# A change to a kernel

A Trainium2 kernel in raw Bass. Each change is traced through the code before it is run; then its result is given, and at the end why.

## The inputs

From the reference program:

~~~python
D_MODEL = 1024
BATCH = 1
SEQ = 1024
DEPTH = 1
DEC_BATCH = 8
DEC_SEQ = 8
PAST_LEN = 1024
PAGE_SIZE = 128
M_HEADS = 4
M_DK = 128
M_DV = 128
M_QK_WIDTH = M_HEADS * M_DK
M_WIDTH = M_HEADS * M_DV
MLSTM_CHUNK = 64
A_GROUPS = ((128, 1), (512, 4), (2048, 16))
A_HPG = 4
A_HD = 64
A_HEADS = len(A_GROUPS) * A_HPG
A_WIDTH = A_HEADS * A_HD
A_OUT_WIDTH = A_HPG * A_HD
A_BLOCK = 128
ROPE_THETA = 10000.0
D_FF = 2816
EPS = 1e-6
COL_SIZES = (M_QK_WIDTH, M_QK_WIDTH, M_WIDTH, M_HEADS, M_HEADS, M_WIDTH,
             A_WIDTH, A_WIDTH, A_WIDTH, D_MODEL, D_MODEL)
D_IN = sum(COL_SIZES)
kernel_name = "mlstm_dilated_swa_gated_macaron_step"
F32 = jnp.float32
_drawn_inputs = setup_inputs
def setup_inputs(seed: int = 0) -> dict:
    key = jax.random.key(seed)
    ks = jax.random.split(key, 32)
    def nrm(k, shape, scale):
        return jax.random.normal(k, shape, F32) * scale
    def gain(k, shape):
        return 1.0 + 0.02 * jax.random.normal(k, shape, F32)
    win_shape = lambda w: (DEPTH, DEC_BATCH, min(w, PAST_LEN), 2, A_HPG, A_HD)
    return {
        "x_prompt": nrm(ks[0], (BATCH, SEQ, D_MODEL), 1.0),
        "x_sample": nrm(ks[1], (DEC_BATCH, DEC_SEQ, D_MODEL), 1.0),
        "state_mlstm_C": nrm(ks[2], (DEPTH, DEC_BATCH, M_HEADS, M_DV, M_DK), 0.5),
        "state_mlstm_n": nrm(ks[3], (DEPTH, DEC_BATCH, M_HEADS, M_DK), 0.5),
        "state_mlstm_m": nrm(ks[4], (DEPTH, DEC_BATCH, M_HEADS), 1.0),
        "cache_win128_kv": nrm(ks[5], win_shape(A_GROUPS[0][0]), 1.0),
        "cache_win512_kv": nrm(ks[6], win_shape(A_GROUPS[1][0]), 1.0),
        "cache_win2048_kv": nrm(ks[7], win_shape(A_GROUPS[2][0]), 1.0),
        "g_ffn1": gain(ks[8], (DEPTH, D_MODEL)),
        "w1_gate": nrm(ks[9], (DEPTH, D_MODEL, D_FF), D_MODEL ** -0.5),
        "w1_up": nrm(ks[10], (DEPTH, D_MODEL, D_FF), D_MODEL ** -0.5),
        "w1_down": nrm(ks[11], (DEPTH, D_FF, D_MODEL), D_FF ** -0.5),
        "g_mix": gain(ks[12], (DEPTH, D_MODEL)),
        "w_in": nrm(ks[13], (DEPTH, D_MODEL, D_IN), D_MODEL ** -0.5),
        "b_igate": nrm(ks[14], (DEPTH, M_HEADS), 0.1),
        "b_fgate": 3.0 + 3.0 * jax.random.uniform(ks[15], (DEPTH, M_HEADS), F32),
        "g_mhead": gain(ks[16], (DEPTH, M_WIDTH)),
        "w_up_m": nrm(ks[17], (DEPTH, M_WIDTH, D_MODEL), M_WIDTH ** -0.5),
        "w_up_a": nrm(ks[18], (DEPTH, A_OUT_WIDTH, D_MODEL), A_OUT_WIDTH ** -0.5),
        "w_out": nrm(ks[19], (DEPTH, D_MODEL, D_MODEL), D_MODEL ** -0.5),
        "g_ffn2": gain(ks[20], (DEPTH, D_MODEL)),
        "w2_gate": nrm(ks[21], (DEPTH, D_MODEL, D_FF), D_MODEL ** -0.5),
        "w2_up": nrm(ks[22], (DEPTH, D_MODEL, D_FF), D_MODEL ** -0.5),
        "w2_down": nrm(ks[23], (DEPTH, D_FF, D_MODEL), D_FF ** -0.5),
        "g_final": gain(ks[24], (D_MODEL,)),
    }
def setup_inputs(seed=0):
    import zlib
    import numpy as np
    out = dict(_drawn_inputs(seed))
    spreads = {}
    factors = {'g_ffn1': 4.366,
     'g_mhead': 48.738,
     'g_ffn2': 7.614,
     'g_final': 8.134,
     'cache_win128_kv': 8.0,
     'cache_win512_kv': 8.0,
     'cache_win2048_kv': 8.0,
     'w_up_a': 4.216}
    for name, (base, spread) in spreads.items():
        noise = np.random.default_rng([zlib.crc32(name.encode()), seed]).standard_normal(out[name].shape)
        drawn = base * np.exp(spread * noise) if base else spread * noise
        out[name] = jnp.asarray(drawn.astype(out[name].dtype))
    for name, factor in factors.items():
        out[name] = (out[name] * factor).astype(out[name].dtype)
    return out
~~~

## The kernel

This version passes the check below. Parts that the changes do not touch are left out, as marked.

~~~python
from contextlib import ExitStack
import numpy as np
import concourse.bass as bass
from concourse import mybir
F32 = mybir.dt.float32
F32R = mybir.dt.float32r
BF16 = mybir.dt.bfloat16
ALU = mybir.AluOpType
ACT = mybir.ActivationFunctionType
AX = mybir.AxisListType
P = 128
D = 1024
KT = D // P
SEQ, NB, T = 1024, 8, 8
SAMP = NB * T
TOK = SEQ + SAMP
F = 2816
FFN_ITERS = F // (2 * P)
CHUNKS = ((0, 384), (384, 384), (768, TOK - 768))
NC = len(CHUNKS)
H = 4
DK = 128
HD = 64
G = 3
NBLK = SEQ // P
# ... lines 26 to 36 left out
PU_UP = PU_F + 20 * NC
PU_FFN2 = PU_UP + KT * NC
AU_IF = 24 * FFN_ITERS
AU_V = AU_IF + NC
AU_OUT = AU_V + 5 * 9
AU_FFN2 = AU_OUT + KT * NC
AU_END = AU_FFN2 + 24 * FFN_ITERS
def v_unit(s, t):
    return AU_IF + 9 * s + t + (NC if s else 0)
def sums_bank(h, c):
    return 0 if h < H - 1 else 4 + c
# ... lines 48 to 51 left out
C_ONES, C_ID, C_G, C_GM, C_EPS, C_ONE, C_BI, C_BF, C_MS, C_N = 0, 128, 256, 288, 292, 293, 294, 295, 296, 297
M_CAUSAL, M_SAMPLE, M_BLOCK, M_N = 0, 128, 192, 200
A_BAND, A_PAIR, A_ID, A_SAMP, A_N = 0, 256, 384, 512, 512 + 1176
SROW = H * T
KEYS_S = 128 + 512 + 512 + 24
SC_WIDTH = (152, 512, 512)
SC_KEY = (0, 152, 664)
# ... lines 59 to 64 left out
    return out
UNITS = attention_units()
NU = len(UNITS)
# ... lines 68 to 74 stand in the diff
    zqko = dram("zqko", (12, P, TOK))
    zgate = dram("zgate", (16, P, TOK))
    qr = dram("qr", (G, 2, P, TOK))
    x_kept = dram("x_kept", (P, KT, TOK))
    vm = dram("vm", (TOK, H, DK + 1))
# ... lines 80 to 83 left out
    o_att = dram("o_att", (SEQ, G, H, HD + 2))
    ctx = ExitStack()
    with ctx:
        at = [16512]
        def place(name, shape, dt=F32, offset=None):
            size = int(np.prod(shape[1:])) * (2 if dt == BF16 else 4)
            size = -(-size // 32) * 32
            o = at[0] if offset is None else offset
            t = nc.alloc_sbuf_tensor_at(name, shape, dt, offset=o)
            if offset is None:
                at[0] += size
            return t
        def overlay(base):
            o = [base]
            def put(name, shape, dt=F32):
                t = place(name, shape, dt, o[0])
                o[0] += -(-int(np.prod(shape[1:])) * (2 if dt == BF16 else 4) // 32) * 32
                assert o[0] <= 229344, (name, o[0])
# ... lines 102 to 107 stand in the diff
        con = place("con", [P, C_N])
        idb = place("idb", [P, P], BF16)
        MIX = at[0]
        h_hi = place("h_hi", [P, KT, TOK], F32R)
        h_lo = place("h_lo", [P, KT, TOK], F32R)
        ACTS = at[0]
        act_hi = place("act_hi", [P, 2, TOK], F32R)
        act_lo = place("act_lo", [P, 2, TOK], F32R)
        TEMP = at[0]
        put = overlay(TEMP)
# ... lines 118 to 120 left out
        put = overlay(TEMP)
        stage = put("stage", [P, 2, 2, 384])
        svm = put("svm", [P, 2, 2, DK + 1])
        sva = put("sva", [P, 2, H, HD + 1])
        at[0] = TEMP + 10496
        silu = place("silu", [P, 2, 384])
        zif_s = place("zif_s", [8, NC, 384], F32, TEMP)
        assert at[0] <= 229344
        at[0] = TEMP + 10496 + 3072
# ... lines 130 to 134 left out
        assert at[0] <= 229344
        put = overlay(ACTS)
        cost = put("cost", [P, TOK])
        sint = put("sint", [P, TOK])
        W32 = P + T
# ... lines 140 to 152 left out
        put = overlay(MIX)
        qT, kT, nM, nm, v1, Wd, qw, hn, oT, Cs = ([] for _ in range(10))
        for s in range(2):
# ... lines 156 to 160 left out
            Cs.append(put(f"Cs{s}", [P, NB, DK + 1]))
        ss = put("ss", [P, TOK])
        Cp = put("Cp", [P, 2, DK + 1])
        kw = put("kw", [P, 2, DK])
        Pm = put("Pm", [P, 2, P])
        vex = put("vex", [SAMP, NB, DK + 1])
# ... lines 167 to 171 left out
        put = overlay(16512)
        aqk = put("aqk", [HD, 2, 2, H, SEQ])
        aq, ak = aqk[:, :, 0], aqk[:, :, 1]
        av = put("av", [P, 2, NBLK, H * (HD + 1)])
# ... lines 176 to 179 left out
        put = overlay(MIX)
        kc = [put("kc0", [P, 2, 1152])]
        vc = [put("vc0", [P, 9, H * (HD + 1)])]
        sqs = put("sqs", [P, G, 2, SAMP])
        sks = put("sks", [P, G, 2, SAMP])
        vnw = put("vnw", [G * T, NB, H * (HD + 1)])
        smk = put("smk", [SROW, KEYS_S])
        soT = put("soT", [HD, H, NB, T])
        kc += [put(f"kc{i}", [P, 2, 1152]) for i in (1, 2)]
        vc += [put("vc1", [P, 9, H * (HD + 1)])]
        put = overlay(16512)
        spx = put("spx", [SROW, 2, KEYS_S])
        sqb = put("sqb", [P, G, 2, NB, SROW])
        spt = put("spt", [P, 10, SROW])
        smb = put("smb", [SROW, KEYS_S], BF16)
# ... lines 195 to 202 left out
        put = overlay(ACTS)
        mx_hi = [put("mx_hi0", [P, 6, 384], F32R)]
        mx_lo = [put("mx_lo0", [P, 6, 384], F32R)]
# ... lines 206 to 212 stand in the diff
        bank = lambda b, w: ps[:, b, 0:w]
        sem = lambda name: ctx.enter_context(nc.semaphore(name))
        acc_free = sem("acc_free")
# ... lines 216 to 221 left out
        att_in = [sem(f"att_in{i}") for i in range(2)]
# ... lines 223 to 243 left out
        head_in = [sem(f"head_in{i}") for i in range(2)]
        late_in = [sem(f"late_in{i}") for i in range(2)]
        x_saved = sem("x_saved")
# ... lines 247 to 252 stand in the diff
        hi_split = sem("hi_split")
        hm_out = sem("hm_out")
        hn_ready = sem("hn_ready")
# ... lines 256 to 285 left out
        rs_read = sem("rs_read")
        rs_ready = sem("rs_ready")
        rstd_ready = sem("rstd_ready")
        s_const = sem("s_const")
# ... lines 290 to 307 left out
        sqb_ready = sem("sqb_ready")
# ... lines 309 to 331 left out
        def _(sp):
# ... lines 333 to 349 left out
            for j in range(3):
                slab_behind(S_F + j, j)
                a, w = CHUNKS[j]
                sp.dma_start(x_kept[:, :, a:a + w], x[:, :, a:a + w]).then_inc(x_saved, 16)
# ... lines 354 to 358 left out
            def load_keys(g):
                s = g % 2
                for half in range(2):
                    for dst, src in ((aq, qr), (ak, kr_out)):
                        sp.dma_start(dst[32 * half:32 * half + 32, s],
                                     src[g, half, :, 0:SEQ].rearrange("(h p) t -> p h t", h=H)).then_inc(att_in[s], 16)
# ... lines 365 to 376 left out
            sp.dma_start(gcol[0:SAMP, 8, :], rows[2, :, SEQ:TOK].rearrange("h p -> p h"), allow_slow_non_contiguous=True).then_inc(mix_const, 16)
            def load_head(h):
                s = h % 2
                for dst, src in ((nM[s][:], rows[0, h].unsqueeze(0).to_broadcast([P, TOK])),
                                 (kT[s][:], zqko[4 + h]), (qT[s][:], zqko[h]),
                                 (nm[s][:], rows[1, h].unsqueeze(0).to_broadcast([P, TOK])),
                                 (v1[s][:, 0:8], vm[0:SEQ, h].rearrange("(n p) e -> p n e", p=P)),
                                 (v1[s][0:SAMP, 8], vm[SEQ:TOK, h])):
# ... lines 385 to 387 left out
                for dst, src in ((Cs[s][:], state_in[h]), (oT[s][:], zqko[8 + h])):
                    sp.dma_start(dst, src).then_inc(late_in[s], 16)
# ... lines 390 to 402 stand in the diff
            load_keys(1)
            load_values(1)
            load_head(1)
            load_late(1)
            last_of = [max(u for u, x_ in enumerate(UNITS) if x_[0] == g) for g in range(G)]
            def store_outputs(u):
                g, blk, h0, nh, nk = UNITS[u]
                sp.wait_ge(o_ready, u + 1)
                o = o_att[:, g, h0:h0 + nh, :]
                src = ao[:, u % 2, 0:nh]
                if g == 0:
                    sp.dma_start(o[blk * P:(blk + 1) * P], src).then_inc(o_stored[u % 2], 16)
                elif g == 1:
                    r, qb = blk // 2, blk % 2
                    o = o.rearrange("(q p r) h e -> r q p h e", p=P, r=4)
                    sp.dma_start(o[r, qb], src).then_inc(o_stored[u % 2], 16)
                else:
                    sp.dma_start(o.rearrange("(i u) h e -> u i h e", u=8)[blk], src).then_inc(o_stored[u % 2], 16)
                if u == last_of[0]:
                    load_keys(2)
                    load_values(2)
# ... lines 424 to 431 left out
            def load_sample():
                load_keys_s(0)
                for half in range(2):
                    for r in range(2):
                        for dst, src in ((sqs, qr), (sks, kr_out)):
                            for g in range(G):
                                sp.dma_start(dst[64 * r + 32 * half:64 * r + 32 * half + 32, g],
                                             src[g, half, :, SEQ:TOK].rearrange("(p r d) t -> r d p t", p=2, r=2)[r]).then_inc(s_const, 16)
# ... lines 440 to 445 stand in the diff
                    sp.wait_ge(cp_ready, 8 * h)
                    sp.dma_start(c_out[h - 1], Cp[:, 0]).then_inc(cp_out, 16)
                    sp.wait_ge(hn_ready, 9 * h)
                    sp.wait_ge(cs_ready, 8 * h)
                    sp.dma_start(cs_out[h - 1], Cs[(h - 1) % 2][:]).then_inc(cs_outd, 16)
                    if h + 1 < H:
# ... lines 452 to 460 stand in the diff
                        sp.wait_ge(cs_outd, 16 * h)
                        load_late(h + 1)
                    else:
                        sp.wait_ge(cs_outd, 16 * h)
                        sp.dma_start(smk[:], amasks[0:SROW, A_SAMP:A_N]).then_inc(s_const, 16)
# ... lines 466 to 470 left out
            sp.dma_start(mix[H - 1], ss[:]).then_inc(hm_out, 16)
# ... lines 472 to 474 left out
            for s in range(2):
                sp.wait_ge(o_stored[s], 16 * len(UNITS[s::2]))
# ... lines 477 to 505 left out
            for h in range(H):
                sp.dma_start(mix[4 + h // 2, 64 * (h % 2):64 * (h % 2) + 64, SEQ:TOK],
# ... lines 508 to 511 left out
            for c in range(NC):
                a, w = CHUNKS[c]
                for d in range(KT):
                    n = KT * c + d
                    if n >= 2:
                        sp.wait_ge(sg_read, n - 1)
                    sp.dma_start(sgate[:, n % 2, :, 0:w],
# ... lines 519 to 528 stand in the diff
                for j in range(3):
                    slab_behind(3 * i + j, j)
            for c in range(NC):
                a, w = CHUNKS[c]
                for k in range(KT):
                    q = KT * c + k
# ... lines 535 to 550 left out
        def _(pe):
# ... lines 552 to 560 left out
            def norm_sums(n, c):
# ... lines 562 to 564 left out
                for k in range(KT):
                    q = 24 * n + 8 * c + k
                    pe.wait_ge(sq_ready, q + 1)
                    pe.matmul(bank(SUM_BANK[c], w), ones, sq[:, q % 2, 0:w], start=(k == 0), stop=(k == KT - 1)).then_inc(sq_free, 1)
# ... lines 569 to 571 left out
            def pair_unit(j, c, unit, par):
                a, w = CHUNKS[c]
                pe.wait_ge(pair_free, unit + 1)
                for half, full in ((0, gate_full), (1, up_full)):
                    products(bank(2 * par + half, w), lambda k: (
                        whi[:, j, (8 * half + k) * P:(8 * half + k + 1) * P],
                        wlo[:, j, (8 * half + k) * P:(8 * half + k + 1) * P],
                        h_hi[:, k, a:a + w], h_lo[:, k, a:a + w]), KT).then_inc(full, 1)
# ... lines 580 to 613 left out
            for s in range(5):
                j = (S_V + s) % 3
                pe.wait_ge(slab_ready, S_V + s + 1)
                for t in range(9):
# ... lines 618 to 622 left out
                    products(bank(4 + v % 4, 256), lambda k: (h_hi[:, k, a:a + P], h_lo[:, k, a:a + P],
                                                              whi[:, j, k * 256:(k + 1) * 256],
                                                              wlo[:, j, k * 256:(k + 1) * 256]), KT).then_inc(acc_full, 1)
# ... lines 626 to 629 left out
                if s == 0:
                    for c, (a, w) in enumerate(CHUNKS):
                        v = if_unit(c)
                        pe.wait_ge(acc_free, v + 1)
                        products(bank(4 + v % 4, w), lambda k: (
                            whi[:, S_IF % 3, k * 256:k * 256 + P], wlo[:, S_IF % 3, k * 256:k * 256 + P],
                            h_hi[:, k, a:a + w], h_lo[:, k, a:a + w]), KT).then_inc(acc_full, 1)
# ... lines 637 to 656 left out
            def scores(w):
                h, c, n, tok = where(w)
                s = h % 2
                if c == 0:
                    pe.wait_ge(head_in[s], HEAD_IN * (h // 2 + 1))
                if w == 0:
                    pe.wait_ge(pair_free, PU_UP + 2)
                    pe.wait_ge(acc_free, 4 + AU_OUT)
                else:
                    pe.wait_ge(kw_ready, w)
                    pe.wait_ge(pm_ready, w)
                if h > 0 and 3 <= c <= 5:
                    pe.wait_ge(rs_read, 3 * (h - 1) + c - 2)
                pe.transpose(ps[0:n, 0, 0:P], kT[s][:, tok], ident)
                pe.matmul(ps[0:n, 1, 0:n], kT[s][:, tok], qT[s][:, tok], start=True, stop=True).then_inc(ts_full, 1)
# ... lines 672 to 700 left out
            def states(w):
# ... lines 702 to 704 left out
                if c < 8:
# ... lines 706 to 708 left out
                    pe.matmul(ps[:, 3, 0:DK + 1], kw[:, w % 2, :], v1[s][:, c, :], start=True, stop=True).then_inc(cu_full, 1)
                else:
                    pe.wait_ge(cp_ready, 8 * h + 8)
                    for q in range(NB):
# ... lines 713 to 716 left out
                        pe.matmul(ps[:, 3 - q % 2, 0:DK + 1], kw[0:SAMP, w % 2, :], vex[:, q, :],
                                  start=True, stop=True).then_inc(su_full, 1)
            def norm_head(h, c):
# ... lines 720 to 723 left out
                else:
                    pe.wait_ge(p_ready, NU)
                    pe.wait_ge(pt_ready, NU)
                pe.matmul(bank(sums_bank(h, c), w), ones, ss[:, a:a + w], start=True, stop=True).then_inc(ss_full, 1)
# ... lines 728 to 734 left out
            def att_scores(u):
                g, blk, h0, nh, nk = UNITS[u]
                s = g % 2
                if u == 0:
                    pe.wait_ge(amb_ready, 1)
                if u == 0 or UNITS[u - 1][0] != g:
                    pe.wait_ge(att_in[s], ATT_IN[g])
                if u >= 2:
                    pe.wait_ge(p_ready, u - 1)
                b = 4 + u % 2
                mask = (amb[:, 256:384] if g == 2 else amb[:, 256 - 128 * nk:256])
                pe.matmul(ps[:, b, :], idb[:], mask.unsqueeze(1).to_broadcast([P, nh, nk * P]), start=True, stop=False)
                for i in range(nh):
                    q = tokens(aq[:, s, h0 + i, :], g, blk)
                    k = tokens(ak[:, s, h0 + i, :], g, blk - (nk - 1), nk)
                    mm = pe.matmul(ps[:, b, i * nk * P:(i + 1) * nk * P], q, k, start=False, stop=(i == nh - 1))
                mm.then_inc(as_full, 1)
            def att_turn(u):
                pe.wait_ge(p_ready, u + 1)
                if u >= 1:
                    pe.wait_ge(pt_ready, u)
                for i in range(4):
                    mm = pe.transpose(ps[:, 6, i * P:(i + 1) * P], ap_[:, u % 2, i * P:(i + 1) * P], ident)
                mm.then_inc(pt_full, 1)
            def att_values(u):
                g, blk, h0, nh, nk = UNITS[u]
# ... lines 761 to 766 stand in the diff
                        mm = pe.matmul(ps[:, 7, i * (HD + 1):(i + 1) * (HD + 1)],
# ... lines 768 to 791 stand in the diff
                norm_head(H - 1, c)
            def s_scores(b):
                if b == 0:
                    pe.wait_ge(sqb_ready, 1)
                    pe.wait_ge(o_ready, NU)
# ... lines 797 to 800 left out
                pe.wait_ge(s_const, S_CONST)
                pe.wait_ge(s_in[b % 3], 16 * (b // 3 + 1))
                for i, wd in enumerate(SC_WIDTH):
                    pe.matmul(ps[0:SROW, i, 0:wd], idb[0:SROW, 0:SROW], smb[:, SC_KEY[i]:SC_KEY[i] + wd], start=True, stop=False)
                for p in range(2):
                    last = p == 1
                    pe.matmul(ps[0:SROW, 0, 0:128], sqb[:, 0, p, b, :], kc[b % 3][:, p, 0:128], start=False, stop=False)
                    for g in range(G):
                        pe.matmul(ps[0:SROW, 0, 128 + T * g:128 + T * g + T], sqb[:, g, p, b, :],
                                  sks[:, g, p, T * b:T * b + T], start=False, stop=(last and g == G - 1))
                    pe.matmul(ps[0:SROW, 1, :], sqb[:, 1, p, b, :], kc[b % 3][:, p, 128:640], start=False, stop=last)
                    mm = pe.matmul(ps[0:SROW, 2, :], sqb[:, 2, p, b, :], kc[b % 3][:, p, 640:1152], start=False, stop=last)
                mm.then_inc(ss2_full, 1)
            def s_turn(b):
# ... lines 815 to 820 left out
                pe.transpose(ps[0:G * T, 3, 9 * SROW:10 * SROW], spx[:, b % 2, 128:152], ident[0:SROW, 0:SROW]).then_inc(st_full, 1)
            def s_values(b):
                if b == 0:
                    pe.wait_ge(rs_read, 3 * H)
# ... lines 825 to 830 left out
                pe.matmul(ps[0:SROW, 4, 0:H * (HD + 1)], spt[0:G * T, 9, :], vnw[:, b, :], start=False, stop=True).then_inc(sv_full, 1)
            def s_out_turn(b):
# ... lines 833 to 835 left out
                for h in range(H):
                    mm = pe.matmul(ps[0:HD, 5, T * h:T * h + T], so[:, b % 2, h, :], ident[0:SROW, T * h:T * h + T], start=True, stop=True)
# ... lines 838 to 873 left out
            for s in range(4):
                j = (S_OUT + s) % 3
                pe.wait_ge(slab_ready, S_OUT + s + 1)
                for c, (a, w) in enumerate(CHUNKS):
                    pe.wait_ge(pair_free, PU_UP + KT * (c + 1) + 2)
                    for dd in range(2):
                        v = AU_OUT + 6 * s + 2 * c + dd
                        pe.wait_ge(acc_free, v + 1)
                        products(bank(4 + v % 4, w), lambda k: (
                            whi[:, j, k * 256 + dd * P:k * 256 + (dd + 1) * P], wlo[:, j, k * 256 + dd * P:k * 256 + (dd + 1) * P],
                            h_hi[:, k, a:a + w], h_lo[:, k, a:a + w]), KT).then_inc(acc_full, 1)
# ... lines 885 to 891 left out
        def _(act):
            eps = con[:, C_EPS:C_EPS + 1]
            def norm(n, x_done):
                def squares(c):
# ... lines 896 to 905 left out
                    act.activation(rstd[:, c % 2, 0:w], bank(SUM_BANK[c], w), ACT.Sqrt, bias=eps, scale=1.0 / D).then_inc(std_ready, 1)
                def highs(c):
                    a, w = CHUNKS[c]
                    for k in range(KT):
                        q = 24 * n + 8 * c + k
                        act.wait_ge(ht_ready, q + 1)
                        act.activation(h_hi[:, k, a:a + w], htmp[:, q % 2, 0:w], ACT.Copy).then_inc(hhi_ready, 1)
# ... lines 913 to 924 left out
            def ffn(n):
                pu, fu = (0, 0) if n == 0 else (PU_FFN2, 6 * FFN_ITERS)
                with act.Fori(0, FFN_ITERS) as i:
                    for j in range(2):
                        for c, (a, w) in enumerate(CHUNKS):
# ... lines 930 to 932 left out
                            act.activation(silu[:, par, 0:w], bank(2 * par, w), ACT.Silu).then_inc(silu_done, 1)
                            act.wait_ge(mul_done, 6 * i + (fu + k + 1))
                            act.activation(act_hi[:, j, a:a + w], bank(2 * par + 1, w), ACT.Copy).then_inc(acthi_done, 1)
# ... lines 936 to 947 left out
            for s in range(5):
                for t in range(9):
# ... lines 950 to 954 left out
                    else:
                        act.dma_start(va_out[tok, s - 2, :], sva[rws, n % 2].rearrange("p h e -> p (h e)")).then_inc(v_stored[n % 2], 16)
                if s == 0:
# ... lines 958 to 961 left out
                    for dst, h0 in ((zi, 0), (zf, H)):
                        for h in range(H):
                            r = slice(8 * h, 8 * h + 8)
                            act.dma_start(dst[r, 0:P], zif[h0 + h, 0:SEQ].rearrange("(c t) -> c t", t=P)).then_inc(gates_in, 16)
                            act.dma_start(dst[r, P:W32], zif[h0 + h, SEQ:TOK].rearrange("(b t) -> b t", t=T)).then_inc(gates_in, 16)
            def store(u, dst):
                act.dma_start(dst, stage[:, u % 2, :, 0:dst.shape[-1]]).then_inc(stored[u % 2], 16)
            def plain(u, kind, pair, c):
# ... lines 970 to 973 left out
                for half, full in ((0, gate_full), (1, up_full)):
                    act.wait_ge(full, PU_F + u + 1)
                    ins = act.activation(stage[:, par, half, 0:w], bank(2 * par + half, w),
                                         ACT.Sigmoid if kind == 2 else ACT.Copy, scale=DK ** -0.5 if kind == 1 else 1.0)
                ins.then_inc(pair_free, 1)
# ... lines 979 to 986 left out
            act.activation(gl[:], ge[:], ACT.Ln, bias=con[0:32, C_ONE:C_ONE + 1]).then_inc(gl_ready, 1)
# ... lines 988 to 1002 left out
            def gate_unit(i, j, c):
# ... lines 1004 to 1007 left out
                for half, full in ((0, gate_full), (1, up_full)):
                    act.wait_ge(full, 6 * i + (PU_F + 36 + k + 1))
                    ins = act.activation(stage[:, par, half, 0:w], bank(2 * par + half, w), ACT.Sigmoid)
                ins.then_inc(pair_free, 1)
# ... lines 1012 to 1025 left out
            for n, t in enumerate((ge, gl, gna)):
                for h in range(H):
                    r = slice(8 * h, 8 * h + 8)
                    act.dma_start(rows[n, h, 0:SEQ].rearrange("(c t) -> c t", t=P), t[r, 0:P]).then_inc(grows_out, 16)
                    act.dma_start(rows[n, h, SEQ:TOK].rearrange("(b t) -> b t", t=T), t[r, P:W32]).then_inc(grows_out, 16)
            act.dma_start(ms_out, gmn[:, P + T - 1:P + T]).then_inc(ms_stored, 16)
            gate_unit(0, 1, 1)
            gate_unit(0, 1, 2)
            with act.Fori(1, 4) as i:
                for j in range(2):
                    for c in range(NC):
                        gate_unit(i, j, c)
            def exps(h):
                s = h % 2
                act.wait_ge(arg_ready, h + 1)
                act.activation(ecol[:, s], ecol[:, s], ACT.Exp)
                act.activation(Wd[s][:, 0:SEQ], Wd[s][:, 0:SEQ], ACT.Exp)
                act.activation(Wd[s][0:SAMP, SEQ:TOK], Wd[s][0:SAMP, SEQ:TOK], ACT.Exp).then_inc(wd_ready, 1)
                if h > 0:
                    late_exps(h)
            def late_exps(h):
                s = h % 2
                act.activation(nm[s][:], nm[s][:], ACT.Exp)
                act.activation(wsc[:, s, 1:2], wsc[:, s, 1:2], ACT.Exp)
                act.activation(qw[s][:], qw[s][:], ACT.Exp).then_inc(exp_ready, 1)
            def keys(w):
                h, c = divmod(w, 9)
                act.wait_ge(ts_full, w + 1)
                if c == 0:
                    act.wait_ge(wd_ready, h + 1)
                if w >= 2:
                    act.wait_ge(cu_full, 8 * ((w - 2) // 9) + min((w - 2) % 9 + 1, 8))
                    act.wait_ge(su_full, 8 * ((w - 1) // 9))
                if c < 8:
                    act.activation(kw[:, w % 2, :], ps[:, 0, 0:P], ACT.Copy,
                                   scale=ecol[:, h % 2, 2, c:c + 1]).then_inc(kw_ready, 1)
                else:
                    act.activation(kw[0:SAMP, w % 2, :], ps[0:SAMP, 0, 0:P], ACT.Copy).then_inc(kw_ready, 1)
            def head_squares(h):
                act.wait_ge(hn_ready, 9 * (h + 1))
                if h > 0:
                    act.wait_ge(hm_out, 16 * h)
                act.activation(ss[:], hn[h % 2][:], ACT.Square).then_inc(sqh_ready, 1)
# ... lines 1069 to 1077 stand in the diff
                act.wait_ge(mx_full, u + 1)
                if u >= 2:
                    act.wait_ge(pt_full, u - 1)
                wd = nk * P
                for i in range(nh):
                    ins = act.activation(ap_[:, u % 2, i * wd:(i + 1) * wd], ps[:, 4 + u % 2, i * wd:(i + 1) * wd], ACT.Exp,
                                         bias=amx[:, u % 4, i:i + 1])
                ins.then_inc(p_ready, 1)
            def att_copy(u):
                act.wait_ge(pt_full, u + 1)
# ... lines 1088 to 1105 stand in the diff
                    head_scale(h - 1, c - 1)
                if c == 6 and h + 1 < H:
                    exps(h + 1)
            head_squares(H - 1)
            for c in range(NC):
                head_scale(H - 1, c)
            def branch_high(c, k):
# ... lines 1113 to 1115 left out
                act.activation(mx_hi[c % 2][:, k, 0:w], mxin[:, n % 4, 0:w], ACT.Copy).then_inc(mx_hid, 1)
            for b in range(NB):
# ... lines 1118 to 1120 left out
                for i, wd in enumerate(SC_WIDTH):
                    ins = act.activation(spx[:, b % 2, SC_KEY[i]:SC_KEY[i] + wd], ps[0:SROW, i, 0:wd], ACT.Exp,
                                         bias=smx[:, b % 2, 3:4])
                ins.then_inc(sp_ready, 1)
# ... lines 1125 to 1131 left out
            for c, (a, w) in enumerate(CHUNKS):
                for d in range(KT):
                    n = KT * c + d
                    act.wait_ge(mg_ready, n + 1)
                    act.activation(h_hi[:, d, a:a + w], bank(2 * (d % 2) + 1, w), ACT.Copy).then_inc(mg_hid, 1)
                    if c + 1 < NC and d >= 2:
# ... lines 1138 to 1143 left out
        def _(dve):
            steps = [0]
            def link(ins):
                steps[0] += 1
                ins.then_inc(dve_step, 1)
                dve.wait_ge(dve_step, steps[0])
# ... lines 1150 to 1154 left out
            def norm(n, x_done):
                gains = con[:, C_G + 8 * n:C_G + 8 * n + 8]
                def scaled(c, k):
# ... lines 1158 to 1169 left out
                    ins = dve.scalar_tensor_tensor(htmp[:, q % 2, 0:w], x[:, k, a:a + w], gains[:, k:k + 1],
                                                   rstd[:, c % 2, 0:w], ALU.mult, ALU.mult)
                    ins.then_inc(ht_ready if n < 3 else y_ready, 1)
# ... lines 1173 to 1277 left out
            for j in range(6):
                for c, (a, w) in enumerate(CHUNKS):
                    u = 18 + 3 * j + c
                    par = u % 2
                    scale = HD ** -0.5 if j < 3 else 1.0
# ... lines 1283 to 1295 left out
            for c in range(NBLK):
                link(dve.tensor_tensor(mtmp[:, c, :], mrow[:, :, c], lr[:, 1, :, c], ALU.max))
                ins = dve.tensor_tensor(mrow[:, :, c + 1], mtmp[:, c, :], lr[:, 0, :, c], ALU.add)
# ... lines 1299 to 1330 left out
            def sample_parts(h):
# ... lines 1332 to 1338 left out
                for b in range(NB):
                    ins = dve.tensor_scalar(vex[:, b, :], v1[s][0:SAMP, 8, :], own[:, s, b:b + 1], None, ALU.mult)
                ins.then_inc(samp_ready, 1)
# ... lines 1342 to 1351 left out
            def new_state(w):
# ... lines 1353 to 1362 left out
                if c == 0:
                    dve.tensor_copy(dst, ps[:, 3, 0:DK + 1]).then_inc(cp_ready, 1)
                else:
                    dve.scalar_tensor_tensor(dst, Cp[:, c % 2], ecol[:, h % 2, 0, c:c + 1], ps[:, 3, 0:DK + 1],
                                             ALU.mult, ALU.add).then_inc(cp_ready, 1)
            def sample_states(h):
                for b in range(NB):
                    n = 8 * h + b
                    dve.wait_ge(su_full, n + 1)
                    dve.scalar_tensor_tensor(Cs[h % 2][:, b], Cs[h % 2][:, b], ecol[:, h % 2, 1, b:b + 1],
                                             ps[:, 3 - b % 2, 0:DK + 1], ALU.mult, ALU.add).then_inc(cs_ready, 1)
            def hidden(w):
# ... lines 1375 to 1377 left out
                tok = slice(c * P, c * P + n)
# ... lines 1379 to 1381 left out
                link(dve.scalar_tensor_tensor(den[:, 0:n], ps[:, b, P:P + n], -1.0, nm[h % 2][:, tok], ALU.mult, ALU.max))
                link(dve.tensor_tensor(den[:, 0:n], ps[:, b, P:P + n], den[:, 0:n], ALU.max))
                link(dve.reciprocal(den[:, 0:n], den[:, 0:n]))
                dve.tensor_tensor(hn[h % 2][:, tok], ps[:, b, 0:n], den[:, 0:n], ALU.mult).then_inc(hn_ready, 1)
            def finish(h):
                dve.wait_ge(rs_ready, h + 1)
                link(dve.scalar_tensor_tensor(ss[:], hn[h % 2][:], con[:, C_GM + h:C_GM + h + 1], ss[:], ALU.mult, ALU.mult))
                dve.tensor_tensor(ss[:], ss[:], oT[h % 2][:], ALU.mult).then_inc(head_done, 1)
            def att_max(u):
                nh = UNITS[u][3]
                dve.wait_ge(as_full, u + 1)
                if u >= 4:
                    dve.wait_ge(o_ready, u - 3)
                dve.tensor_reduce(amx[:, u % 4, 0:nh], ps[:, 4 + u % 2, :].rearrange("p (h k) -> p h k", h=nh), AX.X, ALU.max,
                                  negate=True).then_inc(mx_full, 1)
            def att_out(u):
                nh = UNITS[u][3]
                dve.wait_ge(ov_full, u + 1)
                if u >= 2:
# ... lines 1401 to 1406 stand in the diff
            dve.wait_ge(gcol_ready, 1)
# ... lines 1408 to 1424 stand in the diff
                if c == 7:
                    sample_parts(h)
                if c == 8:
# ... lines 1428 to 1448 stand in the diff
                dve.wait_ge(ss2_full, b + 1)
                for i, wd in enumerate(SC_WIDTH):
                    last = dve.tensor_reduce(smx[:, s, i:i + 1], ps[0:SROW, i, 0:wd], AX.X, ALU.max)
                link(last)
                dve.tensor_reduce(smx[:, s, 3:4], smx[:, s, 0:3], AX.X, ALU.max, negate=True).then_inc(smx_ready, 1)
            def s_turned(b):
# ... lines 1455 to 1458 left out
                dve.tensor_copy(spt[0:G * T, 9, :], ps[0:G * T, 3, 9 * SROW:10 * SROW]).then_inc(spt_ready, 1)
            def s_outputs(b):
                dve.wait_ge(sv_full, b + 1)
                link(dve.reciprocal(smx[:, b % 2, 0:1], ps[0:SROW, 4, HD:HD + 1]))
# ... lines 1463 to 1467 left out
            def group_weights(n):
# ... lines 1469 to 1473 left out
                link(dve.tensor_tensor(ocm[:, s], nmax[:, 0], nmax[:, 1], ALU.min))
                link(dve.tensor_tensor(ocm[:, s], ocm[:, s], nmax[:, 2], ALU.min))
                dve.tensor_tensor(ocw[:, s], ocm[:, s].unsqueeze(1).to_broadcast([P, G, H]), nmax,
                                  ALU.subtract).then_inc(ocw_ready, 1)
            def combine(n):
# ... lines 1479 to 1483 left out
                link(last)
                link(dve.tensor_tensor(oacc[:, s], oc[:, s, 0, :, 0:HD + 1], oc[:, s, 1, :, 0:HD + 1], ALU.add))
                dve.tensor_tensor(oacc[:, s], oacc[:, s], oc[:, s, 2, :, 0:HD + 1], ALU.add).then_inc(oc_read, 1)
                dve.wait_ge(oc_read, n + 1)
                link(dve.reciprocal(ocm[:, s], oacc[:, s, :, HD]))
# ... lines 1489 to 1539 left out
            for s in range(4):
                dve.wait_ge(x_back2 if s else x_back, 16)
                for c, (a, w) in enumerate(CHUNKS):
                    for dd in range(2):
# ... lines 1544 to 1546 left out
                        dve.tensor_tensor(x[:, d, a:a + w], bank(4 + v % 4, w), x[:, d, a:a + w], ALU.add).then_inc(acc_free, 1)
# ... lines 1548 to 1578 left out
def kernel(x_prompt, x_sample, state_mlstm_C, state_mlstm_n, state_mlstm_m,
# ... lines 1580 to 1641 left out
    ins = dict(stream=stream, xT=xT, cols=cols, masks=masks, amasks=am, cos_t=cos_t, sin_t=sin_t,
# ... lines 1643 to 1646 left out
    ins = {k: np.ascontiguousarray(v) for k, v in ins.items()}
# ... lines 1648 to 1663 left out
~~~

## The check

Each version is built for the chip and then run in the instruction-level simulator with its race detector on. The run must end, and the outputs must be finite and agree with the reference within bounds. A version can fail by a data race, a semaphore race, a deadlock, NaN or inf, wrong values, a read of memory that it has not written, or a refusal by the build. The simulator fills memory that was never written with NaN and refuses most reads of bytes that still belong to an earlier tile. The race detector takes semaphore waits and drains, with what follows from them, as order. Queue order serves between TensorE's matmuls and transposes, except in the row-tile case below; on another engine it does not order a compute instruction's write after an earlier compute instruction's read, whatever the distance. It also counts as data races, when nothing orders them, two engines on one PSUM bank and 32-partition quadrant, reads included; two matmuls from different row tiles of one tiling mode into one bank and quadrant; and two Pool instructions in which different Q7 cores both read or both write the same 16 partitions, the cores being counted from each operand's start partition. A wait on an engine's compute instruction covers its earlier compute instructions. Most reads of SBUF or PSUM bytes last written under another tensor's name are refused, padding included.

## Change 1, to the kernel above

~~~diff
--- before.py
+++ after.py
@@ -68,7 +68,9 @@
 HEAD_IN = 16 * 6
 LATE_IN = 16 * 2
 S_CONST = 16 * (1 + 9 * G)
-ATT_IN = (16 * 5, 16 * 8, 16 * (5 + 5))
+ATT_IN = (16 * 4, 16 * 4, 16 * 8)
+AV_IN = (16, 16 * 4, 16 * 2)
+LEAD = 3
 def program(nc, stream, xT, cols, masks, amasks, cos_t, sin_t, state_in, m_in, kc_in, vc_in,
             y_out, c_out, m_out, cs_out, ms_out, kr_out, va_out):
     dram = lambda name, shape: nc.dram_tensor(name, shape, F32).ap()
@@ -102,6 +104,7 @@
                 return t
             return put
         x = place("x", [P, KT, TOK])
+        RAW = at[0]
         raw = place("raw", [P, 3, SLAB])
         whi = place("whi", [P, 3, SLAB], F32R)
         wlo = place("wlo", [P, 3, SLAB], F32R)
@@ -206,7 +209,7 @@
         mxin = put("mxin", [P, 4, 384])
         sgate = put("sgate", [P, 2, 2, 384])
         mgt = put("mgt", [P, 384])
-        put = overlay(16512)
+        put = overlay(RAW - 2 * 6 * 384 * 4)
         mx_hi.append(put("mx_hi1", [P, 6, 384], F32R))
         mx_lo.append(put("mx_lo1", [P, 6, 384], F32R))
         ps = nc.alloc_psum_tensor("ps", [P, 8, 512], F32)
@@ -247,6 +250,8 @@
         gt_full = sem("gt_full")
         gcol_ready = sem("gcol_ready")
         wd_ready = sem("wd_ready")
+        ln_ready = sem("ln_ready")
+        av_in = [sem(f"av_in{i}") for i in range(2)]
         x_back = sem("x_back")
         x_back2 = sem("x_back2")
         hhi_ready = sem("hhi_ready")
@@ -390,13 +395,13 @@
             def load_values(g):
                 s = g % 2
                 if g == 0:
-                    sp.dma_start(av[:, s], va_out[0:SEQ, g].rearrange("(n p) e -> p n e", p=P)).then_inc(att_in[s], 16)
+                    sp.dma_start(av[:, s], va_out[0:SEQ, g].rearrange("(n p) e -> p n e", p=P)).then_inc(av_in[s], 16)
                 elif g == 1:
                     v = va_out[0:SEQ, g].rearrange("(q p r) e -> r p q e", p=P, r=4)
                     for r in range(4):
-                        sp.dma_start(av[:, s, 2 * r:2 * r + 2], v[r]).then_inc(att_in[s], 16)
+                        sp.dma_start(av[:, s, 2 * r:2 * r + 2], v[r]).then_inc(av_in[s], 16)
                 else:
-                    sp.dma_start(av[:, s], va_out[0:SEQ, g].rearrange("(i u) e -> i u e", u=8)).then_inc(att_in[s], 16)
+                    sp.dma_start(av[:, s], va_out[0:SEQ, g].rearrange("(i u) e -> i u e", u=8)).then_inc(av_in[s], 16)
             load_head(0)
             load_values(0)
             load_late(0)
@@ -440,6 +445,8 @@
                 for g in range(G):
                     sp.dma_start(vnw[T * g:T * g + T], va_out[SEQ:TOK, g].rearrange("(b t) e -> t b e", t=T)).then_inc(s_const, 16)
                 load_values_s(0)
+            for u in range(LEAD):
+                store_outputs(u)
             for w in range(9 * H):
                 h, c = divmod(w, 9)
                 if h > 0 and c == 0:
@@ -452,9 +459,9 @@
                         load_head(h + 1)
                     else:
                         load_sample()
-                if w < NU:
-                    store_outputs(w)
-                if h > 0 and c == 6:
+                if w + LEAD < NU:
+                    store_outputs(w + LEAD)
+                if h > 0 and c == 5:
                     sp.wait_ge(head_done, h)
                     sp.dma_start(mix[h - 1], ss[:]).then_inc(hm_out, 16)
                     if h + 1 < H:
@@ -519,10 +526,11 @@
                                  zgate.rearrange("(j d) p t -> d p j t", j=2)[d, :, :, a:a + w]).then_inc(sg_in[n % 2], 16)
                     if c + 1 < NC and d >= 2:
                         load_branch(c + 1, d - 2)
-                    if n == KT * 2 + 2:
+                    if n == 2:
+                        sp.dma_start(x[:, 0:3], x_kept[:, 0:3]).then_inc(x_back, 16)
+                    if n == KT * NC - 1:
                         sp.wait_ge(up_full, PU_UP + KT * 2)
-                        sp.dma_start(x[:, 0:2], x_kept[:, 0:2]).then_inc(x_back, 16)
-                        sp.dma_start(x[:, 2:KT], x_kept[:, 2:KT]).then_inc(x_back2, 16)
+                        sp.dma_start(x[:, 3:KT], x_kept[:, 3:KT]).then_inc(x_back2, 16)
             for s in range(S_UP + 6, 3 * (-(-(S_UP + 6) // 3))):
                 slab_behind(s, s % 3)
             with sp.Fori(-(-(S_UP + 6) // 3), SLABS // 3) as i:
@@ -761,6 +769,8 @@
                 pe.wait_ge(pt_ready, u + 1)
                 if u >= 1:
                     pe.wait_ge(o_ready, u)
+                if u == 0 or UNITS[u - 1][0] != g:
+                    pe.wait_ge(av_in[g % 2], AV_IN[g])
                 for i in range(nh):
                     for k in range(nk):
                         hh = (h0 + i) * (HD + 1)
@@ -768,24 +778,29 @@
                                        apt[:, u % 2, (i * nk + k) * P:(i * nk + k + 1) * P],
                                        av[:, g % 2, blk - (nk - 1) + k, hh:hh + HD + 1], start=(k == 0), stop=(k == nk - 1))
                 mm.then_inc(ov_full, 1)
+            att_scores(0)
+            for u in range(LEAD):
+                att_scores(u + 1)
+                att_turn(u)
+                att_values(u)
             scores(0)
-            att_scores(0)
             for w in range(9 * H):
                 h, c = divmod(w, 9)
+                u = w + LEAD
                 if w + 1 < 9 * H:
                     scores(w + 1)
-                if w + 1 < NU:
-                    att_scores(w + 1)
-                if w < NU:
-                    att_turn(w)
+                if u + 1 < NU:
+                    att_scores(u + 1)
+                if u < NU:
+                    att_turn(u)
                 if c < 8:
                     states(w)
                     outputs(w)
                 else:
                     outputs(w)
                     states(w)
-                if w < NU:
-                    att_values(w)
+                if u < NU:
+                    att_values(u)
                 if h > 0 and 1 <= c <= 3:
                     norm_head(h - 1, c - 1)
             for c in range(NC):
@@ -1069,9 +1084,11 @@
             def head_scale(h, c):
                 a, w = CHUNKS[c]
                 act.wait_ge(ss_full, 3 * h + c + 1)
-                act.activation(ss[:, a:a + w], bank(sums_bank(h, c), w), ACT.Ln, bias=eps, scale=1.0 / DK).then_inc(rs_read, 1)
+                act.activation(ss[:, a:a + w], bank(sums_bank(h, c), w), ACT.Copy).then_inc(rs_read, 1)
                 if c == 2:
                     act.wait_ge(rs_read, 3 * h + 3)
+                    act.activation(ss[:], ss[:], ACT.Ln, bias=eps, scale=1.0 / DK).then_inc(ln_ready, 1)
+                    act.wait_ge(ln_ready, h + 1)
                     act.activation(ss[:], ss[:], ACT.Exp, scale=-0.5).then_inc(rs_ready, 1)
             def att_exps(u):
                 g, blk, h0, nh, nk = UNITS[u]
@@ -1088,18 +1105,23 @@
                 if u >= 2:
                     act.wait_ge(ov_full, u - 1)
                 act.activation(apt[:, u % 2, :], ps[:, 6, :], ACT.Copy).then_inc(pt_ready, 1)
-            exps(0)
-            keys(0)
             att_exps(0)
-            late_exps(0)
+            for u in range(LEAD):
+                att_copy(u)
+                att_exps(u + 1)
+                if u == 0:
+                    exps(0)
+                    keys(0)
+                    late_exps(0)
             for w in range(9 * H):
                 h, c = divmod(w, 9)
                 if w + 1 < 9 * H:
                     keys(w + 1)
-                if w < NU:
-                    att_copy(w)
-                if w + 1 < NU:
-                    att_exps(w + 1)
+                u = w + LEAD
+                if u < NU:
+                    att_copy(u)
+                if u + 1 < NU:
+                    att_exps(u + 1)
                 if h > 0 and c == 0:
                     head_squares(h - 1)
                 if h > 0 and 1 <= c <= 3:
@@ -1401,6 +1423,16 @@
                     dve.wait_ge(o_stored[u % 2], 16 * (u // 2))
                 dve.tensor_copy(ao[:, u % 2, 0:nh, 0:HD + 1], ps[:, 7, 0:nh * (HD + 1)].rearrange("p (h e) -> p h e", h=nh))
                 dve.tensor_copy(ao[:, u % 2, 0:nh, HD + 1], amx[:, u % 4, 0:nh]).then_inc(o_ready, 1)
+            def sample_queries():
+                dve.wait_ge(s_const, S_CONST)
+                dve.tensor_copy(smb[:], smk[:])
+                link(dve.memset(sqb[:], 0.0))
+                for r in range(2):
+                    for p in range(2):
+                        h, rw = 2 * p + r, slice(64 * r, 64 * r + 64)
+                        ins = dve.tensor_copy(sqb[rw, :, p, :, T * h:T * h + T],
+                                              sqs[rw, :, p, :].rearrange("d g (b t) -> d g b t", t=T))
+                ins.then_inc(sqb_ready, 1)
             dve.wait_ge(gt_full, 1)
             dve.tensor_copy(gcol[:, 0:8, :].rearrange("p c h -> p h c"),
                             ps[:, 4, 0:32].rearrange("p (h c) -> p h c", h=H)).then_inc(gcol_ready, 1)
@@ -1408,17 +1440,23 @@
             dve.wait_ge(att_const, 16)
             dve.wait_ge(idb_ready, 1)
             dve.tensor_copy(amb[:], amf[:]).then_inc(amb_ready, 1)
+            att_max(0)
+            att_max(1)
             dve.wait_ge(mix_const, 16 * 4)
             args(0)
-            att_max(0)
+            for u in range(LEAD):
+                att_out(u)
+                if u + 2 <= LEAD:
+                    att_max(u + 2)
             weights(0)
             queries(0)
             for w in range(9 * H):
                 h, c = divmod(w, 9)
                 if w + 1 < 9 * H:
                     weights(w + 1)
-                if w + 1 < NU:
-                    att_max(w + 1)
+                u = w + LEAD
+                if u + 1 < NU:
+                    att_max(u + 1)
                 if c < 8:
                     new_state(w)
                 hidden(w)
@@ -1428,21 +1466,14 @@
                     sample_states(h)
                     if h + 1 < H:
                         queries(h + 1)
-                if w < NU:
-                    att_out(w)
+                if u < NU:
+                    att_out(u)
                 if c == 4 and h > 0:
                     finish(h - 1)
                 if c == 5 and h + 1 < H:
                     args(h + 1)
-            dve.wait_ge(s_const, S_CONST)
-            dve.tensor_copy(smb[:], smk[:])
-            link(dve.memset(sqb[:], 0.0))
-            for r in range(2):
-                for p in range(2):
-                    h, rw = 2 * p + r, slice(64 * r, 64 * r + 64)
-                    ins = dve.tensor_copy(sqb[rw, :, p, :, T * h:T * h + T],
-                                          sqs[rw, :, p, :].rearrange("d g (b t) -> d g b t", t=T))
-            ins.then_inc(sqb_ready, 1)
+                if w == 9 * H - 2:
+                    sample_queries()
             finish(H - 1)
             def s_max(b):
                 s = b % 2
~~~

### Trace

1. The hunks in order.
 - Constants: `ATT_IN` becomes (64, 64, 128); `AV_IN` = (16, 64, 32) and `LEAD = 3` are new.
 - `RAW` records the offset where `raw` starts.
 - `mx_hi1`/`mx_lo1` move from 16512 to `RAW - 18432`.
 - Semaphores `ln_ready` and `av_in` are added.
 - SP `load_values` increments `av_in` in place of `att_in`.
 - SP calls `store_outputs` for units 0..2 before the loop, then for `w + LEAD`; the late-head block moves from c == 6 to c == 5.
 - SP reloads `x[:, 0:3]` at n == 2 and `x[:, 3:KT]` at n == 23.
 - PE `att_values` waits on `av_in`; three attention units run ahead of `scores(0)`; the loop uses u = w + 3.
 - ACT `head_scale` copies the sums, then takes one Ln over all of `ss`.
 - ACT prologue: three copies/exps, with `exps(0)`, `keys(0)`, `late_exps(0)` placed under `u == 0`.
 - DVE: `sample_queries` becomes a function called at w == 34; three units run ahead; the loop is shifted.

2. `ATT_IN` and `AV_IN`. `load_keys` issues 2 halves x 2 tensors = 4 DMAs, so 64 per group. On slot 0 group 0 gives 64 and group 2 brings it to 128; slot 1 gets 64. `load_values` gives 16 for group 0, 4 x 16 = 64 for group 1, and 16 more on slot 0 for group 2, making 32. All six constants agree. Could group 2's increments meet group 0's wait? `load_keys(2)` follows `sp.wait_ge(o_ready, u + 1)` at `last_of[0]`, which needs every group 0 value product, so PE is past its group 0 waits.

3. `mx_hi1`. `x` takes 8*1088*4 = 34816 bytes, 16512 to 51328, so `RAW` = 51328 and the pair covers 32896 to 51328. `x[:, 0:3]` ends at 16512 + 13056 = 29568. The early reload is therefore disjoint from the pair, and no space grows. Whether the sample buffers in 16512..29568 are finished at n == 2 rests on `sg_read` and on left-out lines.

4. PE now runs `att_scores(0)` before `scores(0)`, whose waits `pair_free >= PU_UP + 2` and `acc_free >= 4 + AU_OUT` used to come first. Could bank 4 still be owned by the V accumulation? `att_scores(0)` waits `amb_ready >= 1`, which DVE raises after its `gcol` copy out of bank 4. The printed `acc_free` increment is on DVE, and ACT's V loop shows only DMAs, so the earlier bank 4..7 evacuations appear to precede `amb_ready` in DVE's stream; a wait on an engine's compute instruction covers its earlier compute instructions. Banks 0..3 keep the `pair_free` wait. No failure shows here, though some evacuation lines are left out.

5. PE's prologue, with its waits:
 - `att_scores(0)`: `amb_ready`, `att_in[0] >= 64`; `as_full` = 1.
 - u = 0: `att_scores(1)`; `att_turn(0)` needs `p_ready >= 1`; `att_values(0)` needs `pt_ready >= 1` and `av_in[0] >= 16`.
 - u = 1: `att_scores(2)` needs `p_ready >= 1`; `att_turn(1)` needs `p_ready >= 2` and `pt_ready >= 1`; `att_values(1)` needs `pt_ready >= 2` and `o_ready >= 1`.
 - u = 2: `att_scores(3)`, `att_turn(2)` with `p_ready >= 3`, `att_values(2)` with `pt_ready >= 3`.
 - Only then `scores(0)`, whose second matmul carries `.then_inc(ts_full, 1)`.

6. DVE's prologue: `att_max(0)`, `att_max(1)`, `mix_const >= 64`, `args(0)`, `att_out(0)`, `att_max(2)`, `att_out(1)`, `att_max(3)`, `att_out(2)`, then `weights(0)`. Maxima 0 and 1 need `as_full` 1 and 2, which PE gives without `att_out`. `args(0)` comes before `att_out(0)`, so `arg_ready` does not depend on later units. In the loop `att_max(w + 4)` covers 4..34. DVE alone closes no cycle.

7. ACT's prologue, in stream order: `att_exps(0)` makes `p_ready` = 1. At u = 0, `att_copy(0)` waits `pt_full >= 1` and makes `pt_ready` = 1; `att_exps(1)` makes `p_ready` = 2. Next, still under `if u == 0:`, come `exps(0)`, which waits `arg_ready >= 1`, and `keys(0)`, which begins with `act.wait_ge(ts_full, w + 1)`, that is `ts_full >= 1`. `att_copy(1)` stands after all of this.
 Who raises `ts_full` to 1? The printed increment is in `scores`, and `scores(0)` comes after the whole three-unit PE prologue. Can PE get there while ACT waits in `keys(0)`? With `p_ready` = 2 and `pt_ready` = 1, PE finishes `att_values(0)`, `att_scores(2)` and `att_turn(1)`, then reaches `att_values(1)`: `pe.wait_ge(pt_ready, u + 1)` with u = 1 asks for 2. The printed increment of `pt_ready` is in `att_copy`, and the second one is ACT's `att_copy(1)`, behind `keys(0)`. PE holds at `pt_ready` 1 of 2 and ACT at `ts_full` 0 of 1. The Trainium skill's PSUM page makes ScalarE's queue strict FIFO, and its TensorE page says matmuls stay in program order with only LDWEIGHTS pulled ahead, so neither engine passes its blocked wait.

8. Could an unseen increment break the cycle? In the earlier code `keys(w)` with `ts_full >= w + 1` matched one `scores(w)` each, and `pt_ready >= u + 1` matched one `att_copy(u)`. An extra early increment would make those counts wrong. The cycle stands on the printed lines.

9. DVE follows into the stall: `att_out(0)` completes, `att_max(2)` has `as_full` = 3, then `att_out(1)` waits `ov_full >= 2` for ever. SP stores unit 0 and stops at `o_ready >= 2`. No engine is left to free PE or ACT.

10. Remaining places, briefly. The unit count is 15 + 12 + 8 = 35, so the last `att_out(34)` falls at w = 31. `sample_queries` at w = 34 therefore overwrites `aqk` slot 0 after its last reads. Its `s_const` count is 24 + 3 + 1 = 28 DMAs, matching `S_CONST`, and `smk` is issued at SP's w = 32 after `head_done >= 3`, which `finish(2)` raises at DVE's w = 31. In `head_scale`, `rs_read` orders the copies before Ln, and `ln_ready >= h + 1` orders Ln before Exp. These hold, but lie beyond the stall.

11. Ranking: the ACT/PE cycle is met within the first two attention units on every schedule. No earlier race, unwritten read or illegal operand was found. The forecast is a hang: ACT in `keys(0)` on `ts_full`, PE in `att_values(1)` on `pt_ready`.

Verdict before the run: it deadlocks (chance of passing: 2 in 100).

### Result

The version deadlocked.

~~~text
DeadlockException: Deadlock detected!
simulate(): machine quiescent with 8 timeline(s) still parked — deadlock:
  Core 0: PE waits for ACT, ACT waits for PE.
  The program has branches, so an instruction said to be still to come may never run.
  Core 0: PE is stuck at I-4395 (EventSemaphore, just before kernel.py:777): pt_ready (Sem179) is 1 and must be >= 2. ACT I-9002 (Activation, kernel.py:1107) would add 1, but comes 5 instructions after I-8996, where ACT is stuck; 33 more instructions would add to it.
  Core 0: ACT is stuck at I-8996 (EventSemaphore, just before kernel.py:1075): ts_full (Sem221) is 0 and must be >= 1. PE I-4420 (Matmult, kernel.py:679) would add 1, but comes 20 instructions after I-4395, where PE is stuck; 35 more instructions would add to it.
  Core 0: SP is stuck at I-290 (DMACopy, kernel.py:419): o_ready (Sem168) is 1 and must be >= 2. DVE I-10860 (TensorCopy, kernel.py:1425) would add 1, but comes 1 instruction after I-10859, where DVE is stuck; 33 more instructions would add to it.
  Core 0: PL is stuck at I-718 (RegisterAlu, just before kernel.py:554): raw_in2 (Sem183) is 304 and must be >= 320. SP I-455 (DMACopy, kernel.py:339) would add 16, but comes 110 instructions after I-290, where SP is stuck; 3 more instructions would add to it.
  Core 0: DVE is stuck at I-10859 (TensorCopy, kernel.py:1424): ov_full (Sem174) is 1 and must be >= 2. PE I-4399 (Matmult, kernel.py:777) would add 1, but comes 4 instructions after I-4395, where PE is stuck; 33 more instructions w
~~~

## Trying a fix

Step 7 found it: ACT's stop at `ts_full` 0 of 1 is `keys(0)`, and PE's at `pt_ready` 1 of 2 is `att_values(1)`. The repair puts `keys(0)` behind the prologue copies; `exps(0)` and `late_exps(0)` can stay early, since neither waits on `ts_full`.

~~~diff
--- before.py
+++ after.py
@@ -1112,6 +1112,6 @@
                 if u == 0:
                     exps(0)
-                    keys(0)
                     late_exps(0)
+            keys(0)
             for w in range(9 * H):
                 h, c = divmod(w, 9)
~~~

ACT now serves `att_copy` 0 to 2 and `att_exps` up to 3 before it asks for `ts_full`, so PE can finish its three units and reach `scores(0)`. `arg_ready` needs only the first two maxima, which PE feeds unaided. Every later count pairs up as traced. The risk is a race that the hang hid: early attention against left-out bank evacuations, or the moved `x` reload against sample buffers. A pass is more likely than not. Chance of passing: 77 in 100.

The patched version passed the check.

The pass confirms the cycle and the cure; the patched version was not run on a chip. `keys(0)` gives up its place before `att_copy(1)`, but `scores(0)` comes after PE's prologue, which already needs `att_copy(2)`. Only the place behind `att_exps(3)` is later than the cycle requires. Two claims in the forecast are too wide: `arg_ready` does not need "only the first two maxima", since `dve.wait_ge(mix_const, 16 * 4)` also precedes `args(0)`, and the trace did not pair "every later count".

## Why change 1 failed

The rule that decides the case is program order on both engines: the Trainium skill's PSUM page makes ScalarE's queue strict FIFO, and its TensorE page keeps matmuls in order. Before the change PE ran `scores(0)` ahead of `att_scores(0)`, so the increment that `keys(0)` awaits depended on no attention copy. A chip would hang on the unpatched order as well (not run).

The trace in hindsight. The forecast before the run was right, and steps 7 and 9 decided it: they named the waits of ACT, PE, DVE and SP with their values.

The count of 35 units in step 10 agrees with the message: for `pt_ready`, 1 done, 1 named and 33 more.

Steps 3 and 4 rested on left-out lines, on the last use of the low sample buffers and on who empties banks 4 to 7. The deadlocked run did not reach the early `x` reload. The patched version still reloads `x[:, 0:3]` at n == 2 and still runs `att_scores(0)` before `scores(0)`, and it passed, which settles both doubts for the checker. Step 8's argument about extra increments was inference, and the printed `ts_full` of 0 confirms it.

To carry over. When a software pipeline's prologue is deepened on several in-order engines, list each engine's new order side by side, and check that the increment each wait needs does not stand, directly or through a third engine, behind a wait for something that this engine does only later.
